# A change to a kernel

A Trainium2 kernel in raw Bass. Each change is traced through the code before it is run; then its result is given, and at the end why.

## The inputs

From the reference program:

~~~python
D_MODEL = 2048
BATCH = 1
SEQ = 256
DEPTH = 1
HEAD_DIM = 128
N_HEAD_SLOTS = 8
DILATED_GROUPS = ((128, 1), (512, 4), (2048, 16))
N_GROUPS = len(DILATED_GROUPS)
ATTN_WIDTH = N_HEAD_SLOTS * HEAD_DIM
POOL_WINDOWS = (2, 4, 8, 16)
N_POOL_GROUPS = len(POOL_WINDOWS)
POOL_WIDTH = D_MODEL // 2
POOL_GROUP = POOL_WIDTH // N_POOL_GROUPS
N_BRANCHES = 2
SPLIT_SIZES = (N_GROUPS * ATTN_WIDTH,
               N_GROUPS * ATTN_WIDTH,
               N_GROUPS * ATTN_WIDTH,
               ATTN_WIDTH,
               POOL_WIDTH,
               POOL_WIDTH,
               N_BRANCHES * D_MODEL)
IN_WIDTH = sum(SPLIT_SIZES)
DEEPNORM_ALPHA = (2.0 * DEPTH) ** 0.25
DEEPNORM_BETA = (8.0 * DEPTH) ** -0.25
LN_EPS = 1e-5
NEG_INF = -1e30
kernel_name = "hybrid_dilated_attn_pool_gated_deepnorm"
_drawn_inputs = setup_inputs
def setup_inputs(seed: int = 0) -> dict:
    key = jax.random.key(seed)
    ks = jax.random.split(key, 11)
    f32 = jnp.float32
    x = jax.random.normal(ks[0], (BATCH, SEQ, D_MODEL), f32)
    w_in = jax.random.normal(ks[1], (DEPTH, D_MODEL, IN_WIDTH), f32) * D_MODEL ** -0.5
    b_gate = jax.random.normal(ks[2], (DEPTH, N_BRANCHES * D_MODEL), f32) * 0.02
    w_pool = jax.random.normal(ks[3], (DEPTH, N_POOL_GROUPS, POOL_GROUP, POOL_GROUP), f32) * POOL_GROUP ** -0.5
    pool_scale = 1.0 + 0.02 * jax.random.normal(ks[4], (DEPTH, POOL_WIDTH), f32)
    w_proj_attn = jax.random.normal(ks[5], (DEPTH, ATTN_WIDTH, D_MODEL), f32) * ATTN_WIDTH ** -0.5 * DEEPNORM_BETA
    w_proj_pool = jax.random.normal(ks[6], (DEPTH, POOL_WIDTH, D_MODEL), f32) * POOL_WIDTH ** -0.5 * DEEPNORM_BETA
    w_out = jax.random.normal(ks[7], (DEPTH, D_MODEL, D_MODEL), f32) * D_MODEL ** -0.5 * DEEPNORM_BETA
    ln_gamma = 1.0 + 0.02 * jax.random.normal(ks[8], (DEPTH, D_MODEL), f32)
    ln_beta = 0.02 * jax.random.normal(ks[9], (DEPTH, D_MODEL), f32)
    return {"x": x, "w_in": w_in, "b_gate": b_gate, "w_pool": w_pool, "pool_scale": pool_scale,
            "w_proj_attn": w_proj_attn, "w_proj_pool": w_proj_pool, "w_out": w_out,
            "ln_gamma": ln_gamma, "ln_beta": ln_beta}
def setup_inputs(seed=0):
    import zlib
    import numpy as np
    out = dict(_drawn_inputs(seed))
    spreads = {}
    factors = {'b_gate': 8.0,
     'pool_scale': 8.0,
     'w_proj_attn': 3.109,
     'ln_gamma': 2.862,
     'ln_beta': 2.783}
    for name, (base, spread) in spreads.items():
        noise = np.random.default_rng([zlib.crc32(name.encode()), seed]).standard_normal(out[name].shape)
        drawn = base * np.exp(spread * noise) if base else spread * noise
        out[name] = __import__('jax').numpy.asarray(drawn.astype(out[name].dtype))
    for name, factor in factors.items():
        out[name] = (out[name] * factor).astype(out[name].dtype)
    return out
~~~

## The kernel

This version passes the check below. Parts that the changes do not touch are left out, as marked.

~~~python
from contextlib import ExitStack
import numpy as np
import concourse.bass as bass
from concourse import mybir
F32 = mybir.dt.float32
F32R = mybir.dt.float32r
ALU = mybir.AluOpType
ACT = mybir.ActivationFunctionType
P = 128
SEQ = 256
D_MODEL = 2048
HEADS = 8
HEAD_DIM = 128
DILATED = ((128, 1), (512, 4), (2048, 16))
GROUPS = len(DILATED)
POOL_WINDOWS = (2, 4, 8, 16)
POOL_GROUP = 256
POOL_WIDTH = D_MODEL // 2
POOL_TILES = POOL_WIDTH // P
POOL_STEPS = 4
POOL_COEFS = POOL_STEPS + 1
LN_EPS = 1e-5
ALPHA = 2.0 ** 0.25
SCALE = HEAD_DIM ** -0.5
NEG_INF = -1e30
TT = SEQ // P
KT = D_MODEL // P
OT = D_MODEL // P
HALF = KT // 2
CHUNK = KT * P
RING = 3
AHEAD = 2
WARM_UP = 8
KEEP_UP = 10
PIECES = tuple((k, k + 2) for k in range(0, KT, 2))
ABREAST = RING
SIDE_BY_SIDE = 6
BY_CHUNK = 3
APART = (ABREAST - 1, ABREAST)
PIECE_COLS = SEQ + ABREAST * P
A_STEPS = HEADS
B_STEPS, B_CHUNKS = 4, 12
QK, V_GROUP, V_CHUNKS, V_TILES = 2 * GROUPS, 4, 4, 6
A_BANKED = QK + 3
def groups_by(h):
    return -(-GROUPS * (h + 1) // V_GROUP)
def has_values(h):
    return groups_by(h) > groups_by(h - 1)
def a_chunks(h):
    return A_BANKED + V_CHUNKS * has_values(h)
def z_attn_at(h):
    return QK + V_CHUNKS if has_values(h) else QK + 2
def u_pool_at(h):
    return z_attn_at(h) + 1 if has_values(h) else QK
def z_pool_at(h):
    return u_pool_at(h) + 1
def turns_at(h):
    return z_attn_at(h) - 1
START = [sum(a_chunks(h) for h in range(before)) for before in range(A_STEPS + 1)]
POOL_MAP = START[A_STEPS]
BANKED = [A_BANKED * h + (j if j < QK else max(j - (a_chunks(h) - A_BANKED), QK))
          for h in range(A_STEPS) for j in range(a_chunks(h))]
def value_runs(group):
    first = group * V_GROUP % V_TILES
    fits = min(V_GROUP, V_TILES - first)
    runs = [(0, first, fits)] + ([(fits, 0, V_GROUP - fits)] if fits < V_GROUP else [])
    return [tuple(P * tile for tile in run) for run in runs]
B_FIRST = POOL_MAP + 1
C_FIRST = B_FIRST + B_STEPS * B_CHUNKS
CHUNKS = C_FIRST + OT
BLOCK = 512
ROWS = 5
BLOCKS = D_MODEL // BLOCK
BLOCK_CHUNKS = OT // BLOCKS
BLOCK_KT = KT // BLOCK_CHUNKS
FROM = 1
SCORES_AFTER, SOFTMAX_SUM = QK, QK + 1
VALUE_PARTS = [TT * sum(len(value_runs(g)) for g in range(before)) for before in range(groups_by(A_STEPS - 1) + 1)]
KEYS = SEQ + (GROUPS - 1) * P
PT_BANKS = 2
PAD = 16
LINE = 512
FIRST_TOGETHER, A_TOGETHER, B_TOGETHER = 2, 1, 1
assert all(dilation % TT == 0 for _, dilation in DILATED[1:])
TOKENS = np.arange(SEQ).reshape(P, TT).T.reshape(-1)
def banked(n, j):
    c = n + j
    return BANKED[c] if c < POOL_MAP else A_STEPS * A_BANKED + c - B_FIRST
def bank_of(n, j):
    c = n + j
    return BANKED[c] % 2 if c < POOL_MAP else c % 2
def banked_per(n):
    return B_CHUNKS
def layer_kernel(nc, first_d, x_d, stream_d, bias_d, scale_d, gamma_d, rows_d, row_kind_d, ident_d, mask_d,
                 coef_d, inv_d, beta_d, out_d):
    with ExitStack() as ctx:
        def sem(name):
            return ctx.enter_context(nc.semaphore(name))
        def psum(name, shape):
            return ctx.enter_context(nc.psum_tensor(name, shape, F32))
        arena = ctx.enter_context(nc.sbuf_tensor("arena", [P, 206 * 256], F32))
# ... lines 102 to 104 left out
        def place(at, items):
            made = []
            for name, shape, dt in items:
                made.append(nc.alloc_sbuf_tensor_at(name, [P] + shape, dt, offset=at))
                at += 4 * int(np.prod(shape))
            return at, made
        at, (xt, w_raw, w_hi, w_lo, ident, coef, gate_bias, half_bias, pool_scale,
             nmax, smax, den, rden, stats, mv, rstd, shift_parts, shift,
             row_kind) = place(base, [
                 ("xt", [KT, 2, SEQ], F32R),
                 ("w_raw", [RING, CHUNK], F32), ("w_hi", [RING, CHUNK], F32R),
                 ("w_lo", [RING, CHUNK], F32R), ("ident", [P], F32),
                 ("coef", [POOL_TILES * POOL_COEFS], F32), ("gate_bias", [2 * OT], F32),
                 ("half_bias", [2 * OT], F32), ("pool_scale", [POOL_TILES], F32),
# ... lines 119 to 143 left out
                    ("pool_b", [PAD + SEQ], F32), ("inv", [POOL_TILES, PAD], F32)])
        _, (first_raw,) = place(at_ya + 2048, [("first_raw", [KT * PIECE_COLS], F32)])
        assert at_ya + 2048 + KT * PIECE_COLS * 4 <= at_phase
        _, (zeros,) = place(at_ya, [("zeros", [512], F32R)])
        end_b, (yp, merged) = place(at_phase + (base - at_phase) % LINE, [
            ("yp", [POOL_TILES, 2, SEQ], F32R), ("merged", [OT, 2, SEQ], F32R)])
        _, (yp_f,) = place(end_b - 2 * 2 * SEQ * 4, [("yp_f", [2, 2 * SEQ], F32)])
        _, (res,) = place(at_p, [("res", [TT, D_MODEL], F32)])
        _, (gamma, rows) = place(at_ya, [("gamma", [D_MODEL], F32), ("rows", [D_MODEL], F32)])
        _, (rows_hi, rows_signed) = place(at_phase, [
            ("rows_hi", [D_MODEL], F32), ("rows_signed", [D_MODEL], F32)])
        _, (shift_rows, row_parts) = place(at_szp, [
            ("shift_rows", [TT, P], F32R), ("row_parts", [D_MODEL], F32R)])
        _, (last_hi, last_lo, beta, shifted) = place(base, [
            ("last_hi", [CHUNK], F32R), ("last_lo", [CHUNK], F32R), ("beta", [D_MODEL], F32),
            ("shifted", [2, BLOCK], F32)])
        _, (corr_pair, pair_f) = place(at_szp, [("corr_pair", [2, SEQ], F32), ("pair_f", [2, SEQ], F32)])
        assert max(end_a, end_b) <= nc.sbuf_usable_end, (end_a, end_b, nc.sbuf_usable_end)
        proj_ps = psum("proj_ps", [P, 2, 512])
        attn_ps = psum("attn_ps", [P, 4 * 512])
        value_ps = psum("value_ps", [P, 512])
        mixed_ps = psum("mixed_ps", [P, 512])
        v_ps = (attn_ps[:, 1536:1536 + V_GROUP * P], value_ps[:, 0:V_GROUP * P])
        proj_pair = attn_ps[:, 0:1024].rearrange("p (b c) -> p b c", b=2)
        def block_sum(c, t):
            return (value_ps, mixed_ps)[t] if c % 2 == 0 else attn_ps[:, (2 + t) * 512:(3 + t) * 512]
        HALF_BLOCK = BLOCK // 2
        def last_sum(h):
            return attn_ps[:, 3 * 512:3 * 512 + HALF_BLOCK] if h == 0 else mixed_ps[:, 0:HALF_BLOCK]
        def norm_shift(c):
            return attn_ps[:, c * 512:(c + 1) * 512] if c < 2 else proj_ps[:, c - 2, :]
        piece_landed = [sem(f"piece_landed{q}") for q in range(len(PIECES))]
        consts_landed = sem("consts_landed")
        tail_landed = sem("tail_landed")
        piece_hi_done = sem("piece_hi_done")
        piece_lo_done = sem("piece_lo_done")
        raw_landed = [sem(f"raw_landed{s}") for s in range(RING)]
        zeros_ready = sem("zeros_ready")
        x_hi_done = sem("x_hi_done")
        x_lo_done = sem("x_lo_done")
        hi_split = sem("hi_split")
        lo_split = sem("lo_split")
        chunk_done = sem("chunk_done")
        act_evac = sem("act_evac")
        tanh_done = sem("tanh_done")
        proj_free = sem("proj_free")
        bias_ready = sem("bias_ready")
        qk_split = sem("qk_split")
        scores_ready = sem("scores_ready")
        max_ready = sem("max_ready")
        exp_done = sem("exp_done")
        probs_ready = sem("probs_ready")
        v_hi_done = sem("v_hi_done")
        v_split = sem("v_split")
        pt_ready = sem("pt_ready")
        pt_hi_done = sem("pt_hi_done")
        pt_split = sem("pt_split")
        mixed_ready = sem("mixed_ready")
        mixed_corr_done = sem("mixed_corr_done")
        mixed_free = sem("mixed_free")
        y_split = sem("y_split")
        pool_split = sem("pool_split")
        pool_ready = sem("pool_ready")
        yp_f_ready = sem("yp_f_ready")
        yp_hi_done = sem("yp_hi_done")
        yp_split = sem("yp_split")
        merged_split = sem("merged_split")
        first_rows_done = sem("first_rows_done")
        last_rows_done = sem("last_rows_done")
        rows_added = sem("rows_added")
        rows_split = sem("rows_split")
        row_turned = sem("row_turned")
        shift_rows_ready = sem("shift_rows_ready")
        norm_shift_ready = sem("norm_shift_ready")
        vec = sem("vec")
        var_ready = sem("var_ready")
        std_ready = sem("std_ready")
        shift_ready = sem("shift_ready")
        out_ready = sem("out_ready")
        out_landed = sem("out_landed")
        N_CONSTS = 6
        CONSTS = 16 * N_CONSTS
        block = ctx.enter_context(nc.Block())
        def piece_cols(q):
            return slice(PIECES[q][0] * P, PIECES[q][1] * P)
        def piece_raw(q):
            return first_raw[:, PIECES[q][0] * PIECE_COLS:PIECES[q][1] * PIECE_COLS]
        def piece_x(q):
            before, upto = PIECES[q]
            return piece_raw(q)[:, 0:(upto - before) * SEQ].rearrange("p (k s) -> p k s", s=SEQ)
        def piece_w(q):
            before, upto = PIECES[q]
            return piece_raw(q)[:, (upto - before) * SEQ:(upto - before) * PIECE_COLS].rearrange(
                "p (n c) -> p n c", n=ABREAST)
        def parts_of(q):
            return [slice(n, n + 1) for n in range(ABREAST)] if q < BY_CHUNK else [slice(0, ABREAST)]
        def x_parts_of(q):
            before, upto = PIECES[q]
            return [slice(k, k + 1) for k in range(before, upto)] if q == 0 else [slice(before, upto)]
        def x_parts_done(k):
            q = k // (PIECES[0][1] - PIECES[0][0])
            return k + 1 if q == 0 else PIECES[0][1] + q
        def parts_done(n, q):
            return q * ABREAST + n + 1 if q < BY_CHUNK else BY_CHUNK * (ABREAST - 1) + q + 1
        def apart(j):
            return attn_ps[:, (j - APART[0]) * 512:(j - APART[0] + 1) * 512]
        def landed(eng, n, j, i, per):
            eng.wait_ge(raw_landed[(n + j) % RING], 16 * ((n + j) // RING) + i * (16 * per // RING))
        @block.sync
        def _(sp):
            def load(slot, chunk):
                sp.dma_start(w_raw[:, slot, :], stream_d[chunk, :, :]).then_inc(raw_landed[slot], 16)
            for q, (before, upto) in enumerate(PIECES):
                lies = slice(P * before * PIECE_COLS, P * upto * PIECE_COLS)
                sp.dma_start(piece_raw(q), first_d[lies].rearrange("(p c) -> p c", p=P)).then_inc(piece_landed[q], 16)
            for slot in range(RING):
                load(slot, RING + slot)
            for dst, src in ((mask[:, :, :], mask_d), (ident[:, :], ident_d), (coef[:, :], coef_d),
                             (gate_bias[:, :], bias_d), (pool_scale[:, :], scale_d), (inv[:, :, :], inv_d)):
                sp.dma_start(dst, src).then_inc(consts_landed, 16)
            whole = (CHUNKS - RING) // RING
            with sp.Fori(1, whole) as i:
                for j in range(RING):
                    sp.wait_ge(lo_split, i * (2 * RING) + 2 * (j + 1))
                    sp.dma_start(w_raw[:, j, :],
                                 stream_d[bass.ds(i * RING + (RING + j), 1), :, :]
                                 .rearrange("a p n -> (a p) n")).then_inc(raw_landed[j], 16)
            for n in range(RING * (whole + 1), CHUNKS):
                sp.wait_ge(lo_split, 2 * (n - RING + 1))
                load(n % RING, n)
            for n in range(TT * BLOCKS):
                sp.wait_ge(out_ready, n + 1)
                t, cols = n // BLOCKS, slice(n % BLOCKS * BLOCK, (n % BLOCKS + 1) * BLOCK)
                sp.dma_start(out_d[t, :, cols], res[:, t, cols]).then_inc(out_landed, 16)
            sp.wait_ge(out_landed, 16 * TT * BLOCKS)
        @block.tensor
        def _(pe):
            mm, turn = nc.tensor.matmul, nc.tensor.transpose
            def product(out, a_hi, a_lo, b_hi, b_lo, first=True, last=True):
                mm(out, a_hi, b_hi, start=first, stop=False)
                mm(out, a_hi, b_lo, start=False, stop=False)
                return mm(out, a_lo, b_hi, start=False, stop=last)
            def k_tiles(slot, ks, moving, lo_count=None):
                for k in ks:
                    bank, tile, first, last = moving(k)
                    mm(bank, w_hi[:, slot, k * P:(k + 1) * P], tile.rearrange("p a s -> p (a s)"),
                       start=first, stop=False)
                if lo_count is not None:
                    pe.wait_ge(lo_split, lo_count)
                for k in ks:
                    bank, tile, first, last = moving(k)
                    done = mm(bank[:, SEQ:2 * SEQ], w_lo[:, slot, k * P:(k + 1) * P], tile[:, 0, :],
                              start=False, stop=last)
                return done
            def chunk(n, j, i, per, moving, together=A_TOGETHER, between=None):
                slot = (n + j) % RING
                for half in range(2):
                    count = 2 * (n + j) + half + 1 + i * (2 * per)
                    pe.wait_ge(hi_split if together > 1 else lo_split, count)
                    for k in range(half * HALF, (half + 1) * HALF, together):
                        lo_first = together > 1 and k == half * HALF
                        done = k_tiles(slot, range(k, k + together), moving, count if lo_first else None)
                    if half == 0 and between is not None:
                        between()
                done.then_inc(chunk_done, 1)
            def next_bank(n, j, i):
                pe.wait_ge(proj_free, FROM + banked(n, j) + i * banked_per(n))
            def from_x(bank):
                return lambda k: (proj_ps[:, bank, :], xt[:, k, :, :], k == 0, k == KT - 1)
            def first_bank(n):
                return apart(n) if n in APART else proj_ps[:, n, :]
            def first_part(n, q):
                bank, ks = first_bank(n), range(*PIECES[q])
                pe.wait_ge(piece_hi_done, parts_done(n, q))
                for k in ks:
                    pe.wait_ge(x_lo_done, x_parts_done(k))
                    mm(bank, w_hi[:, n, k * P:(k + 1) * P], xt[:, k, :, :].rearrange("p a s -> p (a s)"),
                       start=(k == 0), stop=False)
                pe.wait_ge(piece_lo_done, parts_done(n, q))
                for k in ks:
                    done = mm(bank[:, SEQ:2 * SEQ], w_lo[:, n, k * P:(k + 1) * P], xt[:, k, 0, :],
                              start=False, stop=(k == KT - 1))
                return done
            def first_chunks():
                for q in range(SIDE_BY_SIDE):
                    for n in range(ABREAST):
                        first_part(n, q)
                for n in range(ABREAST):
                    for q in range(SIDE_BY_SIDE, len(PIECES)):
                        done = first_part(n, q)
                    done.then_inc(chunk_done, 1)
            def scores(i):
                pe.wait_ge(qk_split, i * (2 * GROUPS) + 2 * GROUPS)
                pe.wait_ge(pt_split, FROM + i * PT_BANKS)
                for t in range(TT):
                    q = slice(t * P, (t + 1) * P)
                    out = attn_ps[:, t * 512:(t + 1) * 512].rearrange("p (a c) -> p a c", a=2)
                    for g in range(1, GROUPS):
                        cols = slice((g - 1) * P, g * P)
                        mm(out[:, :, cols], q_hi[:, g, q], keys[:, g, :, q], start=True, stop=False)
                        mm(out[:, 1, cols], q_lo[:, g, q], keys[:, g, 0, q], start=False, stop=True)
                for t in range(TT):
                    q = slice(t * P, (t + 1) * P)
                    done = product(attn_ps[:, 1024 + t * SEQ:1024 + (t + 1) * SEQ], q_hi[:, 0, q], q_lo[:, 0, q],
                                   keys[:, 0, 0, :], keys[:, 0, 1, :])
# ... lines 349 to 362 left out
            def values(c, i):
# ... lines 364 to 366 left out
                for kk in range(BLOCK_KT):
                    k, cols = c * BLOCK_KT + kk, slice(kk * BLOCK, (kk + 1) * BLOCK)
                    if kk % 2 == 0:
                        pe.wait_ge(lo_split, 2 * n + kk // 2 + 1)
                    for t in range(TT):
                        tokens = slice(t * P, (t + 1) * P)
# ... lines 373 to 398 left out
            def pool_map():
                pe.wait_ge(lo_split, 2 * POOL_MAP + 2)
                pe.wait_ge(pool_split, POOL_TILES)
                pe.wait_ge(pt_split, FROM + A_STEPS * PT_BANKS)
# ... lines 403 to 441 left out
            def from_y(k):
                bank, kk = k // HALF, k % HALF
                return (attn_ps[:, bank * 512:(bank + 1) * 512], (ya, yp)[bank][:, kk, :, :],
                        kk == 0, kk == HALF - 1)
            with pe.Fori(0, B_STEPS) as i:
                for j in range(B_CHUNKS):
                    bank = (B_FIRST + j) % 2
                    if j % 3 < 2:
                        chunk(B_FIRST, j, i, B_CHUNKS, from_x(bank), B_TOGETHER)
                    else:
                        pe.wait_ge(y_split, HEADS)
                        pe.wait_ge(yp_split, POOL_TILES // 2)
                        chunk(B_FIRST, j, i, B_CHUNKS, from_y, B_TOGETHER)
                    if j % 3 != 1:
                        next_bank(B_FIRST, j, i)
            def out_weights(n, part):
                return (last_hi, last_lo)[part][:, :] if n == CHUNKS - 1 else (w_hi, w_lo)[part][:, n % RING, :]
            def out_products(n, kk, t):
                c, k = (n - C_FIRST) // BLOCK_CHUNKS, (n - C_FIRST) % BLOCK_CHUNKS * BLOCK_KT + kk
                cols, tokens = slice(kk * BLOCK, (kk + 1) * BLOCK), slice(t * P, (t + 1) * P)
                if k == 0 and c >= 2:
                    pe.wait_ge(rows_added, TT * (c - 2) + t + 1)
                return product(block_sum(c, t)[:, :], merged[:, k, 0, tokens], merged[:, k, 1, tokens],
                               out_weights(n, 0)[:, cols], out_weights(n, 1)[:, cols], k == 0, k == KT - 1)
            pe.wait_ge(merged_split, OT - 1)
            for n in range(C_FIRST, CHUNKS - BLOCK_CHUNKS):
                if n == C_FIRST + BLOCK_CHUNKS - 1:
                    pe.wait_ge(merged_split, OT)
                for kk in range(BLOCK_KT):
                    if kk % 2 == 0:
                        pe.wait_ge(lo_split, 2 * n + kk // 2 + 1)
                    for t in range(TT):
                        done = out_products(n, kk, t)
                done.then_inc(chunk_done, 1)
            for n in range(CHUNKS - BLOCK_CHUNKS, CHUNKS):
                for kk in range(BLOCK_KT):
                    if kk % 2 == 0:
                        pe.wait_ge(lo_split, 2 * n + kk // 2 + 1)
                    done = out_products(n, kk, 0)
            done.then_inc(first_rows_done, 1)
            for h in range(2):
                pe.wait_ge(rows_added, (TT + 2, TT * 3)[h])
                for k in range(KT):
                    n, kk = CHUNKS - BLOCK_CHUNKS + k // BLOCK_KT, k % BLOCK_KT
                    cols = slice(kk * BLOCK + h * HALF_BLOCK, kk * BLOCK + (h + 1) * HALF_BLOCK)
                    done = product(last_sum(h), merged[:, k, 0, P:SEQ], merged[:, k, 1, P:SEQ],
                                   out_weights(n, 0)[:, cols], out_weights(n, 1)[:, cols], k == 0, k == KT - 1)
# ... lines 489 to 495 left out
            for c in range(1, BLOCKS):
                mm(norm_shift(c)[:, :], shift_rows[0:ROWS, 1, :], row_parts[0:ROWS, c * BLOCK:(c + 1) * BLOCK],
                   start=True, stop=True).then_inc(norm_shift_ready, 1)
        @block.scalar
        def _(act):
            activation = nc.scalar.activation
            def hi_part(slot, half):
                cols = slice(half * HALF * P, (half + 1) * HALF * P)
                activation(w_hi[:, slot, cols], w_raw[:, slot, cols], ACT.Copy).then_inc(hi_split, 1)
            def split_hi(n, j, i, per):
                landed(act, n, j, i, per)
                if n or j >= RING or per:
                    act.wait_ge(chunk_done, FROM + n + j - AHEAD + i * per)
                for half in range(2):
                    hi_part((n + j) % RING, half)
            def correction(n, j, i, per, pair=False, own_bank=False):
                act.wait_ge(chunk_done, FROM + n + j + 1 + i * per)
                if pair:
                    act.wait_ge(proj_free, FROM + banked(n, j) - 2 + i * banked_per(n))
                    activation(corr_pair[:, :, :], proj_pair[:, :, SEQ:2 * SEQ], ACT.Copy).then_inc(act_evac, 1)
                else:
                    b = bank_of(n, j)
                    source = (apart(n + j) if own_bank else proj_ps[:, b, :])[:, SEQ:2 * SEQ]
                    activation(corr[:, b, :], source, ACT.Copy).then_inc(act_evac, 1)
                act.wait_ge(proj_free, FROM + banked(n, j) + i * banked_per(n))
            for q, (before, upto) in enumerate(PIECES):
# ... lines 522 to 525 left out
                for n in parts_of(q):
                    activation(w_hi[:, n, piece_cols(q)], piece_w(q)[:, n, :], ACT.Copy).then_inc(piece_hi_done, 1)
            act.sem_inc(hi_split, 2 * ABREAST)
            def exp_probs(i):
                act.wait_ge(max_ready, i + 1)
                for t in range(TT):
                    activation(s_sb[:, t, :], s_sb[:, t, :], ACT.Exp, bias=nmax[:, t:t + 1], scale=SCALE,
                               accum_out=den[:, t:t + 1]).then_inc(exp_done, 1)
            def v_hi_parts(i):
                act.wait_ge(chunk_done, FROM + START[i] + z_attn_at(i))
                for t in range(TT):
                    for source, dst, width in value_runs(groups_by(i) - 1):
                        activation(v_hi[:, t, dst:dst + width], v_ps[t][:, source:source + width],
                                   ACT.Copy).then_inc(v_hi_done, 1)
            def pt_hi_parts(i):
                for b in range(PT_BANKS):
                    act.wait_ge(pt_ready, i * PT_BANKS + b + 1)
                    activation(pt[:, b, 0, :], attn_ps[:, b * 512:(b + 1) * 512],
                               ACT.Copy).then_inc(pt_hi_done, 1)
            def head(i, first):
                for j in range(a_chunks(i)):
# ... lines 547 to 551 left out
                    if not first or j > 0:
                        split_hi(n, AHEAD, 0, 0)
                    if j == z_attn_at(i) - 1 and has_values(i):
                        v_hi_parts(i)
# ... lines 556 to 561 left out
            def mix_correction(i):
                act.wait_ge(mixed_ready, i + 1)
                activation(mixed_corr[:, :], mixed_ps[:, SEQ:2 * SEQ], ACT.Copy).then_inc(mixed_corr_done, 1)
            for i in range(A_STEPS - 1):
                head(i, i == 0)
                mix_correction(i)
            head(A_STEPS - 1, False)
            split_hi(POOL_MAP, AHEAD, 0, 0)
            act.wait_ge(chunk_done, FROM + POOL_MAP + 1)
            act.dma_start(res[:, :, :], x_d).then_inc(tail_landed, 16)
            mix_correction(A_STEPS - 1)
            for g in range(POOL_TILES // 2):
                act.wait_ge(yp_f_ready, g + 1)
                activation(yp[:, 2 * g:2 * g + 2, 0, :],
                           yp_f[:, g % 2, :].rearrange("p (m s) -> p m s", m=2), ACT.Copy).then_inc(yp_hi_done, 1)
            act.wait_ge(bias_ready, 1)
            with act.Fori(0, B_STEPS) as i:
                for j in range(B_CHUNKS):
                    split_hi(B_FIRST, j + AHEAD, i, B_CHUNKS)
                    correction(B_FIRST, j, i, B_CHUNKS, pair=j % 3 == 2)
                    if j % 3 < 2:
                        act.wait_ge(proj_free, FROM + banked(B_FIRST, j) + 1 + i * B_CHUNKS)
                        activation(th_gate[:, j % 3, :], gate_f[:, j % 3, :], ACT.Tanh,
                                   bias=half_bias[:, bass.ds(i * 4 + ((j % 3) * OT + j // 3), 1)],
                                   scale=0.5).then_inc(tanh_done, 1)
            act.wait_ge(chunk_done, FROM + C_FIRST)
            act.dma_start(gamma[:, :], gamma_d).then_inc(tail_landed, 16)
            act.dma_start(beta[:, :], beta_d).then_inc(tail_landed, 16)
            act.dma_start(rows[0:ROWS, :], rows_d).then_inc(tail_landed, 16)
            act.dma_start(row_kind[0:ROWS, 0:2], row_kind_d).then_inc(tail_landed, 16)
            whole = (OT - AHEAD) // RING
            with act.Fori(0, whole) as i:
                for j in range(RING):
                    split_hi(C_FIRST, j + AHEAD, i, RING)
            for e in range(whole * RING + AHEAD, OT - 1):
                split_hi(C_FIRST, e, 0, 0)
            landed(act, CHUNKS - 1, 0, 0, 0)
            for half in range(2):
                cols = slice(half * HALF * P, (half + 1) * HALF * P)
                activation(last_hi[:, cols], w_raw[:, (CHUNKS - 1) % RING, cols], ACT.Copy).then_inc(hi_split, 1)
            activation(rstd[:, 4:5], ident[:, 0:1], ACT.Sqrt)
            for t in range(TT):
                act.wait_ge(var_ready, t + 1)
                activation(rstd[:, t:t + 1], mv[:, t, 2:3], ACT.Sqrt).then_inc(std_ready, 1)
            act.wait_ge(row_turned, 1)
            activation(shift_rows[0:ROWS, 1, :], value_ps[0:ROWS, 0:P], ACT.Copy).then_inc(shift_rows_ready, 1)
        @block.vector
        def _(dve):
            tt, ts = nc.vector.tensor_tensor, nc.vector.tensor_scalar
            stt, copy = nc.vector.scalar_tensor_tensor, nc.vector.tensor_copy
            class Chain:
                count, per, i = 0, 0, 0
                def ready(self):
                    dve.wait_ge(vec, self.count + (self.i * self.per if self.per else 0))
                def add(self, ins):
                    ins.then_inc(vec, 1)
                    self.count += 1
                def link(self, ins):
                    self.add(ins)
                    self.ready()
            chain = Chain()
            for counted in (proj_free, pt_split, v_split, mixed_free):
                dve.sem_inc(counted, FROM)
            def lo_part(slot, half):
                cols = slice(half * HALF * P, (half + 1) * HALF * P)
                tt(w_lo[:, slot, cols], w_raw[:, slot, cols], w_hi[:, slot, cols].bitcast(F32),
                   ALU.subtract).then_inc(lo_split, 1)
            def split_lo(n, j, i, per):
                slot = (n + j) % RING
                for half in range(2):
                    dve.wait_ge(hi_split, 2 * (n + j) + half + 1 + i * (2 * per))
                    lo_part(slot, half)
            def halves_summed(dst, n, j, i, own_bank=False):
                dve.wait_ge(act_evac, banked(n, j) + 1 + i * banked_per(n))
                source = (apart(n + j) if own_bank else proj_ps[:, bank_of(n, j), :])[:, 0:SEQ]
                tt(dst, source, corr[:, bank_of(n, j), :], ALU.add).then_inc(proj_free, 1)
            def freed(n, j, i):
                dve.wait_ge(proj_free, FROM + banked(n, j) + 1 + i * banked_per(n))
            nc.vector.memset(zeros[:, :].bitcast(F32), 0.0).then_inc(zeros_ready, 1)
            for q, (before, upto) in enumerate(PIECES):
                for k in x_parts_of(q):
                    dve.wait_ge(x_hi_done, x_parts_done(k.stop - 1))
                    tt(xt[:, k, 1, :], piece_x(q)[:, k.start - before:k.stop - before, :],
                       xt[:, k, 0, :].bitcast(F32), ALU.subtract).then_inc(x_lo_done, 1)
                for n in parts_of(q):
                    dve.wait_ge(piece_hi_done, parts_done(n.stop - 1, q))
                    tt(w_lo[:, n, piece_cols(q)], piece_w(q)[:, n, :],
                       w_hi[:, n, piece_cols(q)].bitcast(F32), ALU.subtract).then_inc(piece_lo_done, 1)
            dve.sem_inc(lo_split, 2 * ABREAST)
            for pad in (u_pad, pool_a, pool_b):
                chain.add(nc.vector.memset(pad[:, 0:PAD], 0.0))
            chain.ready()
            def sigmoid(z, count, i, per):
                dve.wait_ge(tanh_done, count + i * per)
                chain.link(ts(gate[:, z, :], th_gate[:, z, :], 0.5, 0.5, ALU.mult, ALU.add))
            def masked_max(i):
                dve.wait_ge(scores_ready, i + 1)
                dve.wait_ge(consts_landed, CONSTS)
                chain.add(tt(s_sb[:, :, SEQ:KEYS],
                             attn_ps[:, 0:1024].rearrange("p (t c) -> p t c", t=TT)[:, :, SEQ:2 * SEQ],
                             mask[:, :, SEQ:KEYS], ALU.add))
                for t in range(TT):
                    chain.add(nc.vector.tensor_tensor_reduce(
                        s_sb[:, t, 0:SEQ], attn_ps[:, 1024 + t * SEQ:1024 + (t + 1) * SEQ], mask[:, t, 0:SEQ], 1.0,
                        -3.0e38, ALU.add, ALU.max, smax[:, t:t + 1]))
                chain.ready()
                chain.add(nc.vector.memset(smax[:, 4:6], 0.0))
                for t in range(TT):
                    chain.add(nc.vector.tensor_tensor_reduce(
                        s_sb[:, t, SEQ:KEYS], attn_ps[:, t * 512:t * 512 + SEQ], s_sb[:, t, SEQ:KEYS], 1.0,
                        -3.0e38, ALU.add, ALU.max, smax[:, TT + t:TT + t + 1]))
                chain.ready()
                chain.link(tt(smax[:, 0:TT], smax[:, 0:TT], smax[:, TT:2 * TT], ALU.max))
                ts(nmax[:, 0:2], smax[:, 0:2], -SCALE, None, ALU.mult).then_inc(max_ready, 1)
            def normalise(i):
                dve.wait_ge(exp_done, i * 2 + 2)
                chain.link(nc.vector.reciprocal(rden[:, 0:2], den[:, 0:2]))
                for t in range(TT):
                    ts(s_sb[:, t, :], s_sb[:, t, :], rden[:, t:t + 1], None, ALU.mult).then_inc(probs_ready, 1)
            def pool(h):
                src = u_pad
                for k, dst in enumerate((pool_a, pool_b, pool_a, pool_b)):
# ... lines 684 to 688 left out
                chain.link(tt(pool_a[:, PAD:2 * PAD], src[:, PAD:2 * PAD], tile_of(inv, h), ALU.mult))
                chain.add(tt(sum_f[:, 0:PAD], pool_a[:, PAD:2 * PAD], u_pad[:, PAD:2 * PAD], ALU.subtract))
                chain.link(stt(out=sum_f[:, PAD:SEQ], in0=src[:, 2 * PAD:PAD + SEQ],
                               scalar=coef[:, bass.ds(h * POOL_COEFS + POOL_STEPS, 1)],
                               in1=u_pad[:, 2 * PAD:PAD + SEQ], op0=ALU.mult, op1=ALU.subtract))
                hi, lo = (tile_of(part, h).rearrange("p (a n) -> p a n", a=TT) for part in (p_hi, p_lo))
                chain.link(copy(hi, in_halves(sum_f[:, :])))
                tt(lo, in_halves(sum_f[:, :]), hi.bitcast(F32), ALU.subtract).then_inc(pool_split, 1)
            def in_halves(row):
                return row.rearrange("p (n a) -> p a n", a=TT)
            def tile_of(t, tile):
                return t[:, bass.ds(tile, 1), :].rearrange("p a s -> p (a s)")
            def split(src, parts, tile, signal):
                both = parts[:, bass.ds(tile, 1), :, :].rearrange("p a b s -> p (a b) s")
                chain.link(copy(both[:, 0, :], src))
                tt(both[:, 1, :], src, both[:, 0, :].bitcast(F32), ALU.subtract).then_inc(signal, 1)
            def pt_lo_parts(i):
                for b in range(PT_BANKS):
                    dve.wait_ge(pt_hi_done, i * PT_BANKS + b + 1)
                    tt(pt[:, b, 1, :], attn_ps[:, b * 512:(b + 1) * 512],
                       pt[:, b, 0, :].bitcast(F32), ALU.subtract).then_inc(pt_split, 1)
            def v_lo_parts(i):
                group = groups_by(i) - 1
                runs = value_runs(group)
                for t in range(TT):
                    dve.wait_ge(v_hi_done, VALUE_PARTS[group] + (t + 1) * len(runs))
                    for source, dst, width in runs:
                        tt(v_lo[:, t, dst:dst + width], v_ps[t][:, source:source + width],
                           v_hi[:, t, dst:dst + width].bitcast(F32), ALU.subtract).then_inc(v_split, 1)
            def head(i, first):
                z_attn, u_pool, z_pool = z_attn_at(i), u_pool_at(i), z_pool_at(i)
                for j in range(a_chunks(i)):
# ... lines 721 to 725 left out
                    if j == z_pool:
                        freed(n - 1, 0, 0)
                        pool(i)
                    if not first or j > 0:
                        split_lo(n, AHEAD, 0, 0)
                    if j < QK:
                        g = j // 2
# ... lines 733 to 736 left out
                        tt(lo, qk_f[:, j % 2, :], hi.bitcast(F32),
                           ALU.subtract).then_inc(qk_split, 1)
                    if j == z_attn:
                        halves_summed(gate_f[:, 0, :], n, 0, 0)
# ... lines 741 to 748 left out
                        main, rest = (row.rearrange("p (a n) -> p a n", a=TT)
                                      for row in (proj_ps[:, bank_of(n, 0), 0:SEQ], corr[:, bank_of(n, 0), :]))
                        tt(in_halves(u_pad[:, PAD:PAD + SEQ]), main, rest, ALU.add).then_inc(proj_free, 1)
                    if j == z_pool:
                        halves_summed(gate_f[:, 1, :], n, 0, 0)
                        sigmoid(1, 1 + (z_pool > z_attn), i, 2)
                        chain.add(stt(out=tile_of(szp, i), in0=gate_f[:, 1, :],
                                      scalar=pool_scale[:, bass.ds(i, 1)], in1=gate[:, 1, :],
                                      op0=ALU.mult, op1=ALU.mult))
            def gated_mix(i):
                dve.wait_ge(mixed_corr_done, i + 1)
                tt(mixed_f[:, :], mixed_ps[:, 0:SEQ], mixed_corr[:, :], ALU.add).then_inc(mixed_free, 1)
                dve.wait_ge(mixed_free, FROM + i + 1)
                chain.link(tt(mixed_f[:, :], mixed_f[:, :], silu_za[:, :], ALU.mult))
                split(mixed_f[:, :], ya, i, y_split)
            for i in range(A_STEPS - 1):
                head(i, i == 0)
                gated_mix(i)
            head(A_STEPS - 1, False)
            split_lo(POOL_MAP, AHEAD, 0, 0)
            ts(half_bias[:, :], gate_bias[:, :], 0.5, None, ALU.mult).then_inc(bias_ready, 1)
            gated_mix(A_STEPS - 1)
            chain.per = 0
            for g in range(POOL_TILES // 2):
                if g < POOL_TILES // 2 - 1:
                    dve.wait_ge(pool_ready, g + 1)
                else:
                    dve.wait_ge(chunk_done, FROM + POOL_MAP + 1)
                if g >= 2:
                    dve.wait_ge(yp_split, g - 1)
                tt(yp_f[:, g % 2, :], attn_ps[:, g * 512:(g + 1) * 512],
                   szp[:, 2 * g:2 * g + 2, :].rearrange("p a s -> p (a s)"), ALU.mult).then_inc(yp_f_ready, 1)
                if g % 2 == 1:
                    for b in (g - 1, g):
                        dve.wait_ge(yp_hi_done, b + 1)
                        tt(yp[:, 2 * b:2 * b + 2, 1, :], yp_f[:, b % 2, :].rearrange("p (m s) -> p m s", m=2),
                           yp[:, 2 * b:2 * b + 2, 0, :].bitcast(F32), ALU.subtract).then_inc(yp_split, 1)
            per_b = 4 * 5
            start_b = chain.count
            with dve.Fori(0, B_STEPS) as i:
                chain.i, chain.per = i, per_b
                for j in range(B_CHUNKS):
                    split_lo(B_FIRST, j + AHEAD, i, B_CHUNKS)
                    tanhs = 2 * A_STEPS + j // 3 * 2
                    if j % 3 < 2:
                        if j % 3 == 1:
                            sigmoid(0, tanhs + 1, i, 2 * B_STEPS)
                        halves_summed(gate_f[:, j % 3, :], B_FIRST, j, i)
                    else:
                        sigmoid(1, tanhs + 2, i, 2 * B_STEPS)
                        dve.wait_ge(act_evac, banked(B_FIRST, j) + 1 + i * B_CHUNKS)
                        tt(pair_f[:, :, :], proj_pair[:, :, 0:SEQ], corr_pair[:, :, :],
                           ALU.add).then_inc(proj_free, 1)
                        freed(B_FIRST, j, i)
                        chain.link(tt(pair_f[:, :, :], pair_f[:, :, :], gate[:, :, :], ALU.mult))
                        chain.link(tt(sum_f[:, :], pair_f[:, 0, :], pair_f[:, 1, :], ALU.add))
                        split(sum_f[:, :], merged, i * 4 + j // 3, merged_split)
            assert chain.count - start_b == per_b, chain.count - start_b
            chain.count, chain.per = start_b + per_b * B_STEPS, 0
            def add_rows(c, t):
                at = res[:, t, c * BLOCK:(c + 1) * BLOCK]
                stt(out=at, in0=at, scalar=ALPHA, in1=block_sum(c, t)[:, :],
                    op0=ALU.mult, op1=ALU.add).then_inc(rows_added, 1)
            def statistics(c, t):
                dve.wait_ge(rows_added, TT * c + t + 1)
                chain.add(nc.vector.bn_stats(stats[:, t, c, :], res[:, t, c * BLOCK:(c + 1) * BLOCK]))
            def times_gamma(c, t):
                at = res[:, t, c * BLOCK:(c + 1) * BLOCK]
                chain.add(tt(at, at, gamma[:, c * BLOCK:(c + 1) * BLOCK], ALU.mult))
            def last_half(h):
                cols = slice((BLOCKS - 1) * BLOCK + h * HALF_BLOCK, (BLOCKS - 1) * BLOCK + (h + 1) * HALF_BLOCK)
                at = res[:, 1, cols]
                dve.wait_ge(last_rows_done, h + 1)
                stt(out=at, in0=at, scalar=ALPHA, in1=last_sum(h), op0=ALU.mult, op1=ALU.add).then_inc(rows_added, 1)
                dve.wait_ge(rows_added, TT * (BLOCKS - 1) + 1 + h + 1)
                chain.add(nc.vector.bn_stats(stats[:, 1, BLOCKS - 1 + h, :], at))
                if h == 1:
                    variance(1)
                chain.ready()
                chain.add(tt(at, at, gamma[:, cols], ALU.mult))
            def variance(t):
                chain.ready()
                chain.link(nc.vector.bn_aggr(mv[:, t, 0:2], stats[:, t, 0:BLOCKS + t, :].rearrange("p a s -> p (a s)")))
                ts(mv[:, t, 2:3], mv[:, t, 1:2], LN_EPS, None, ALU.add).then_inc(var_ready, 1)
            def token_rstd(t):
                dve.wait_ge(std_ready, t + 1)
                chain.add(nc.vector.reciprocal(rstd[:, 2 + t:3 + t], rstd[:, t:t + 1]))
            def token_shift(t, parts):
                chain.ready()
                for out in (shift[:, t:t + 1], shift_parts[:, t, 0:1].bitcast(F32R),
                            shift_parts[:, t, 1:2].bitcast(F32R))[0:3 if parts else 1]:
                    chain.add(stt(out=out, in0=mv[:, t, 0:1], scalar=-1.0, in1=rstd[:, 2 + t:3 + t],
                                  op0=ALU.mult, op1=ALU.mult))
                chain.ready()
            def normalise_here(t, c):
                cols = slice(c * BLOCK, (c + 1) * BLOCK)
                at = res[:, t, cols]
                chain.link(stt(out=shifted[:, c % 2, :], in0=gamma[:, cols], scalar=shift[:, t:t + 1],
                               in1=beta[:, cols], op0=ALU.mult, op1=ALU.add))
                stt(out=at, in0=at, scalar=rstd[:, 2 + t:3 + t], in1=shifted[:, c % 2, :],
                    op0=ALU.mult, op1=ALU.add).then_inc(out_ready, 1)
            def normalise_rows(t, c):
                dve.wait_ge(norm_shift_ready, c)
                at = res[:, t, c * BLOCK:(c + 1) * BLOCK]
                stt(out=at, in0=at, scalar=rstd[:, 2 + t:3 + t], in1=norm_shift(c)[:, :],
                    op0=ALU.mult, op1=ALU.add).then_inc(out_ready, 1)
            def split_rows():
                chain.link(copy(rows_hi[0:ROWS, :].bitcast(F32R), rows[0:ROWS, :]))
                chain.link(ts(rows_signed[0:ROWS, :], rows_hi[0:ROWS, :], row_kind[0:ROWS, 1:2], None, ALU.mult))
                stt(out=row_parts[0:ROWS, :], in0=rows[0:ROWS, :], scalar=row_kind[0:ROWS, 0:1],
                    in1=rows_signed[0:ROWS, :], op0=ALU.mult, op1=ALU.add).then_inc(rows_split, 1)
            chain.link(nc.vector.memset(shift_parts[:, :, :], 1.0))
            for e in range(OT - 1):
                if e + AHEAD < OT - 1:
                    split_lo(C_FIRST, e + AHEAD, 0, 0)
                if e + AHEAD == OT - 1:
                    for half in range(2):
                        cols = slice(half * HALF * P, (half + 1) * HALF * P)
                        dve.wait_ge(hi_split, 2 * (CHUNKS - 1) + half + 1)
                        tt(last_lo[:, cols], w_raw[:, (CHUNKS - 1) % RING, cols], last_hi[:, cols].bitcast(F32),
                           ALU.subtract).then_inc(lo_split, 1)
                if e % BLOCK_CHUNKS == BLOCK_CHUNKS - 1:
                    c = e // BLOCK_CHUNKS
# ... lines 872 to 896 left out
            tt(shift_parts[:, 1, 2:3].bitcast(F32R), shift[:, 1:2], shift_parts[:, 1, 0:1],
               ALU.subtract).then_inc(shift_ready, 1)
            normalise_here(1, 0)
            for b in range(1, BLOCKS):
                normalise_rows(1, b)
def _mask():
    t, s = TOKENS[:, None], TOKENS[None, :]
    rows = []
    for tile in range(TT):
        own = slice(tile * P, (tile + 1) * P)
        parts = []
        for g, (window, dilation) in enumerate(DILATED):
            sees = (s <= t) & (t - s <= window) & ((t - s) % dilation == 0)
            m = np.where(sees, 0.0, NEG_INF).astype(np.float32)
            parts.append(m[own] if g == 0 else m[own, own])
        rows.append(np.concatenate(parts, axis=1))
    return np.ascontiguousarray(np.stack(rows, axis=1))
def _pool_tables():
    coef = np.zeros((POOL_TILES, POOL_COEFS), np.float32)
    inv = np.zeros((POOL_TILES, PAD), np.float32)
    for tile in range(POOL_TILES):
        w = POOL_WINDOWS[tile * P // POOL_GROUP]
        coef[tile, :int(np.log2(w))] = 1.0
        coef[tile, POOL_STEPS] = 1.0 / w
        inv[tile] = 1.0 / np.minimum(np.arange(1, PAD + 1), w).astype(np.float32)
    return (np.ascontiguousarray(np.broadcast_to(coef.reshape(1, -1), (P, POOL_TILES * POOL_COEFS))),
            np.ascontiguousarray(np.broadcast_to(inv.reshape(1, POOL_TILES, PAD), (P, POOL_TILES, PAD))))
def _tiles(w):
    k, n = w.shape
    return w.reshape(k // P, P, n // P, P).transpose(2, 1, 0, 3)
def _stream(w_in, w_pool, w_proj_attn, w_proj_pool, w_out):
    cols = _tiles(w_in)
# ... lines 929 to 947 left out
    n += 1
    attn, pool = _tiles(w_proj_attn), _tiles(w_proj_pool)
    last = w_out.reshape(BLOCK_CHUNKS, BLOCK_KT, P, BLOCKS, BLOCK).transpose(3, 0, 2, 1, 4)
    for d in range(OT):
# ... lines 952 to 957 left out
def _first(xt, stream):
    parts = [xt.transpose(1, 0, 2)] + [stream[n].reshape(P, KT, P) for n in range(ABREAST)]
    return np.concatenate([np.concatenate([part[:, before:upto].reshape(P, -1) for part in parts], axis=1).reshape(-1)
                           for before, upto in PIECES])
def kernel(x, w_in, b_gate, w_pool, pool_scale, w_proj_attn, w_proj_pool, w_out, ln_gamma, ln_beta):
# ... lines 963 to 987 left out
    args = [nc.dram_tensor(k, v.shape, mybir.dt.from_np(v.dtype), kind="ExternalInput").ap()
            for k, v in arrays.items()]
    args.append(nc.dram_tensor("out_rows", (TT, P, D_MODEL), F32, kind="ExternalOutput").ap())
# ... lines 991 to 996 left out
~~~

## The check

Each version is built for the chip and then run in the instruction-level simulator with its race detector on. The run must end, and the outputs must be finite and agree with the reference within bounds. A version can fail by a data race, a semaphore race, a deadlock, NaN or inf, wrong values, a read of memory that it has not written, or a refusal by the build. The simulator fills memory that was never written with NaN and refuses most reads of bytes that still belong to an earlier tile.

## Change 1, to the kernel above

~~~diff
--- before.py
+++ after.py
@@ -30,6 +30,7 @@
 CHUNK = KT * P
 RING = 3
 AHEAD = 2
+POOLED = 2
 WARM_UP = 8
 KEEP_UP = 10
 PIECES = tuple((k, k + 2) for k in range(0, KT, 2))
@@ -605,6 +606,20 @@
                 activation(rstd[:, t:t + 1], mv[:, t, 2:3], ACT.Sqrt).then_inc(std_ready, 1)
             act.wait_ge(row_turned, 1)
             activation(shift_rows[0:ROWS, 1, :], value_ps[0:ROWS, 0:P], ACT.Copy).then_inc(shift_rows_ready, 1)
+        @block.gpsimd
+        def _(pool):
+            with pool.Fori(0, B_STEPS) as i:
+                for j in range(AHEAD, B_CHUNKS + AHEAD):
+                    n = B_FIRST + j
+                    if n % RING != POOLED:
+                        continue
+                    pool.wait_ge(lo_split, 2 * n + i * (2 * B_CHUNKS))
+                    for half in range(2):
+                        cols = slice(half * HALF * P, (half + 1) * HALF * P)
+                        pool.wait_ge(hi_split, 2 * n + half + 1 + i * (2 * B_CHUNKS))
+                        nc.gpsimd.tensor_tensor(w_lo[:, POOLED, cols], w_raw[:, POOLED, cols],
+                                                w_hi[:, POOLED, cols].bitcast(F32),
+                                                ALU.subtract).then_inc(lo_split, 1)
         @block.vector
         def _(dve):
             tt, ts = nc.vector.tensor_tensor, nc.vector.tensor_scalar
@@ -631,6 +646,12 @@
                 for half in range(2):
                     dve.wait_ge(hi_split, 2 * (n + j) + half + 1 + i * (2 * per))
                     lo_part(slot, half)
+            def split_lo_shared(n, j, i, per):
+                if (n + j) % RING == POOLED:
+                    return
+                if (n + j - 1) % RING == POOLED:
+                    dve.wait_ge(lo_split, 2 * (n + j) + i * (2 * per))
+                split_lo(n, j, i, per)
             def halves_summed(dst, n, j, i, own_bank=False):
                 dve.wait_ge(act_evac, banked(n, j) + 1 + i * banked_per(n))
                 source = (apart(n + j) if own_bank else proj_ps[:, bank_of(n, j), :])[:, 0:SEQ]
@@ -788,7 +809,7 @@
             with dve.Fori(0, B_STEPS) as i:
                 chain.i, chain.per = i, per_b
                 for j in range(B_CHUNKS):
-                    split_lo(B_FIRST, j + AHEAD, i, B_CHUNKS)
+                    split_lo_shared(B_FIRST, j + AHEAD, i, B_CHUNKS)
                     tanhs = 2 * A_STEPS + j // 3 * 2
                     if j % 3 < 2:
                         if j % 3 == 1:
~~~

### Trace

1. The diff, hunk by hunk.
- `POOLED = 2` is a new constant, naming ring slot 2 of `w_raw`, `w_hi` and `w_lo`.
- A new `@block.gpsimd` body: a `Fori` of 4 trips that writes `w_lo[:, 2, ...]` from `w_raw` and `w_hi`, waits on `lo_split` and `hi_split`, and increments `lo_split`.
- `split_lo_shared` on the Vector engine: skips slot 2, and adds a `lo_split` wait before the chunk that follows a slot-2 chunk.
- The B loop of the Vector engine calls `split_lo_shared` in place of `split_lo`. The C loop is not edited.

2. Constants. `groups_by(h)` for h = 0..7 is 1, 2, 3, 3, 4, 5, 6, 6, so six heads have values (13 chunks each) and two do not (9 each). `POOL_MAP` = 6·13 + 2·9 = 96, `B_FIRST` = 97, `C_FIRST` = 97 + 48 = 145, `CHUNKS` = 161. `B_CHUNKS` = 12 is a multiple of 3, so a chunk's slot is the same on each trip. The B loop splits 99..110 on trip 0 and 135..146 on trip 3. Those with n % 3 == 2 on trip 0 are 101, 104, 107 and 110; on trip 3 they are 137, 140, 143 and 146.

3. Are the new operands legal? GpSimd cannot access PSUM, but `w_lo`, `w_raw` and `w_hi` all lie in SBUF. The subtraction has the dtypes of `lo_part`. Each Q7 core reads here partitions written by another engine, not by an earlier Pool instruction, and the reads follow a `hi_split` wait. The Python name `pool` is local to the gpsimd function; the Vector body's `pool(h)` is another scope. This place is in order.

4. First trip of the loop. Counting two increments per chunk, `lo_split` is 2n when chunks 0..n-1 are split.
- The Vector engine splits 99 and 100, reaching 202.
- Pool waits `lo_split` ≥ 2·101 = 202, then `hi_split` ≥ 203 and 204, and brings `lo_split` to 204.
- The Vector engine skips 101. For 102, `(n + j - 1) % RING` = 101 % 3 = 2, so it waits `lo_split` ≥ 204 before its own increments.
The two engines' increments are ordered both ways here.

5. Is slot 2 of `w_lo` free when Pool writes 101? ACT's hi split of 101 waits `chunk_done` ≥ FROM + 101 - 2 = FROM + 99, so chunk 98, the last user of slot 2, has finished on the tensor engine. Pool's `hi_split` wait inherits that. `w_raw` slot 2 is reloaded with 104 only after `lo_split` ≥ 2·102 = 204, that is after Pool's second half. No overlap arises.

6. Wrap between trips. Chunk 110 goes to Pool at the end of trip 0. On trip 1 the first Vector call has n + j = 99 and i = 1; 98 % 3 = 2, so it waits `lo_split` ≥ 198 + 24 = 222 = 2·111. That covers chunk 110. On trip 0 the same wait is 198, met by chunks up to 98, which the Vector engine split itself. The wrap is guarded.

7. Can the new waits close a cycle? At j = 3 the Vector engine stops for Pool's 101. Pool needs ACT's hi split of 101, issued at ACT's j = 2 after chunk 98 and after the correction of j = 1, whose `proj_free` wait is answered by earlier Vector work. ACT's path to that split needs nothing from the Vector engine at j = 3 or later. No deadlock follows.

8. Exit of the loop. On trip 3, j = 11, the chunk is 97 + 13 + 36 = 146, slot 2, so the Vector engine skips it and Pool owns it. The next Vector split is in the C loop at e = 0: `split_lo(C_FIRST, e + AHEAD, 0, 0)`, chunk 147. This is the plain `split_lo`, which waits only `hi_split` ≥ 295 and 296 and then increments `lo_split`. The added wait for `lo_split` ≥ 2·147 = 294 exists only in `split_lo_shared`, which the C loop does not call.

9. Does another line order Pool's 146 before the Vector engine's 147?
- ACT's hi split of 147 waits `chunk_done` ≥ FROM + 145, meaning chunk 144 is finished. Chunk 144 is gated by `lo_split` ≥ 2·144 + 2 = 290, which says nothing of 146.
- Load 147 waits `lo_split` ≥ 290, also before 146.
- The rest of trip 3's j = 11 on the Vector engine waits on `tanh_done`, `act_evac`, `proj_free` and `vec`; none is raised by Pool. `act_evac` there follows chunk 144 again.
- After the loop stand `memset(shift_parts...)` and its `vec` wait. The omitted lines 872 to 896 come after the split at e = 0, within the `e % BLOCK_CHUNKS` branch.
Pool increments no semaphore except `lo_split`, and no `lo_split` wait stands on the Vector engine between. Pool's two increments of 146 and the Vector engine's two of 147 are therefore unordered.

10. Which waits can be met wrongly? From 292 on, four increments come from two engines.
- The tensor engine at chunk 146 waits `lo_split` ≥ 2·146 + 1 = 293 and then 294. The two increments of 147 can meet both while Pool still writes `w_lo[:, 2, ...]`. `out_products` then reads `w_lo` slot 2 with chunk 143's residuals or a half-written tile.
- Sync's load of 149 (i = 48, j = 2) waits `lo_split` ≥ 288 + 6 = 294 and can overwrite `w_raw` slot 2 while Pool reads it.
The ambiguity is one of the semaphore: the same threshold can be reached by either engine's increment.

11. Does usual timing hide it? Pool needs two halves of 1024 fp32 elements each; the Trainium skill's GPSIMD page gives about 2.6 cycles per element for a two-input operation, about 2.2 µs a half. Pool may start once ACT's first half for 146 is done, early in chunk 144, so it would usually finish near or before the Vector engine's 147. The values could then be right in a given run. That is timing and not order: the PSUM, vector and ACT chains of step 9 do not include Pool, and a race detector judges by order.

12. Remaining places. The A phase and the pool map keep `split_lo`, and Pool's first wait (202) lies beyond them. After 146 Pool issues nothing. `hi_split` is still raised by ACT alone. SBUF use does not grow.

13. Weighing. Inside the B loop the handover is closed in both directions. At its exit, chunk 146 on Pool and chunk 147 on the Vector engine raise `lo_split` with no order between them, and the waits for 293 and 294 can be met by either. The possible data overlaps on `w_lo` and `w_raw` slot 2 follow from this same ambiguous count. The forecast is a semaphore race on `lo_split`, reported where B hands over to C.

Verdict before the run: it fails with a semaphore race (chance of passing: 7 in 100).

### Result

The version failed with a semaphore race.

~~~text
SemaphoreRace: DVE (I-7514) increments semaphore 119:lo_split from 294 to 295 and is not ordered after PE (I-4380)'s wait for it >= 293, which can be met by Pool (I-5930) (incremented it to 293) and also by this update: on hardware the wait may pass after either.
~~~

## Trying a fix

Step 10, resting on steps 8 and 9: DVE's 294 to 295 belongs to chunk 147, PE's wait ≥ 293 and Pool's increment to 293 to chunk 146. Repair: one DVE `lo_split` wait for 294 before the C loop's first split; later splits follow in DVE order.

~~~diff
--- before.py
+++ after.py
@@ -880,4 +880,5 @@
                     in1=rows_signed[0:ROWS, :], op0=ALU.mult, op1=ALU.add).then_inc(rows_split, 1)
             chain.link(nc.vector.memset(shift_parts[:, :, :], 1.0))
+            dve.wait_ge(lo_split, 2 * (C_FIRST + AHEAD))
             for e in range(OT - 1):
                 if e + AHEAD < OT - 1:
~~~

The new wait puts every C-loop increment of DVE after both of Pool's for chunk 146, the ones counted by the waits for 293 and 294. `w_lo` and `w_raw` slot 2 then follow sound counts. The new risk is a deadlock: Pool needs only ACT's split of 146, issued before ACT's j = 11 correction, so nothing behind the new wait feeds it. A data race in left-out lines remains possible, but unlikely. Chance of passing: 93 in 100.

The patched version passed the check.

The run confirms that the wait for 294 closes the exit of the B loop; the patched version was not run on a chip. It cures the fault and gives up any overlap of Pool's 146 with the Vector engine's 147. Calling `split_lo_shared` at e = 0 would add the same wait. "Pool needs only ACT's split of 146" is false: Pool also waits for `lo_split` ≥ 292, met after 145.

## Why change 1 failed

The message and the rule for counted waits decide the case: an increment that a wait did not count is safe if ordered after the wait, or after the increments that the wait counted. Here the Vector engine's first increment for chunk 147 is ordered neither after the tensor engine's wait for 293 nor after Pool's increment to 293. Before the change the Vector engine alone raised `lo_split`, in chunk order.

A chip could be harmed: 147's two increments could release the tensor engine onto `w_lo` slot 2 before Pool has written it. Not run.

The trace in hindsight. The forecast was right, and for the right cause. Steps 8, 9 and 10 decided it, and they hold. The result settles step 11: likely timing did not excuse the missing order. Step 9 relied on left-out lines 872 to 896 only for standing after the split at e = 0, which the printed loop shows. Its words "within the `e % BLOCK_CHUNKS` branch" cannot hold for all of these lines: `last_half` is called in no printed line and needs chunk 160, which is split at e = 13, while that branch is last taken at e = 11. The conclusion is unaffected. Step 10's second hazard, load 149 over `w_raw` slot 2, was not reported. The patched version does not have it: the load's wait for 294 can no longer be met before Pool's second half of 146.

To carry over. When a second engine takes over some increments of a counted semaphore inside a loop, check the first increment after the loop as well. If the last item belongs to the new engine, the other engine's next increment is safe if ordered after the waits that count the last item's increments, or after those increments themselves. A handover wait in the code that follows is one way to do so.
